# A change to a kernel

A Trainium2 kernel in raw Bass. Each change is traced through the code before it is run; then its result is given, and at the end why.

## The inputs

From the reference program:

~~~python
D_MODEL = 1024
BATCH = 1
SEQ = 256
DEPTH = 2
N_MEM = 256
EPS = 1e-6
Q_BLOCK = 128
FFN_DIM = 2816
A_HEADS = 4
A_Q_LORA = 384
A_KV_LORA = 256
A_NOPE = 128
A_ROPE = 64
A_V = 128
ROPE_BASE = 10000.0
B_HEADS = 4
B_HEAD_DIM = 128
B_WIDTH = B_HEADS * B_HEAD_DIM
B_CONV = 4
B_CHUNK = 128
C_HEADS = 8
C_Q_LORA = 384
C_KV_LORA = 256
C_NOPE = 128
C_V = 128
IDX_HEADS = 8
IDX_DIM = 64
TOPK_MAX = 256
X_HEADS = 4
X_HEAD_DIM = 128
AB_IN = A_Q_LORA + A_KV_LORA + A_ROPE + 3 * B_WIDTH
AB_SPLITS = (A_Q_LORA, A_Q_LORA + A_KV_LORA, A_Q_LORA + A_KV_LORA + A_ROPE,
             A_Q_LORA + A_KV_LORA + A_ROPE + B_WIDTH, A_Q_LORA + A_KV_LORA + A_ROPE + 2 * B_WIDTH)
AB_MIX = A_HEADS * A_V + B_WIDTH
C_IN = C_Q_LORA + C_KV_LORA + IDX_HEADS * IDX_DIM + IDX_DIM + IDX_HEADS
C_SPLITS = (C_Q_LORA, C_Q_LORA + C_KV_LORA, C_Q_LORA + C_KV_LORA + IDX_HEADS * IDX_DIM,
            C_Q_LORA + C_KV_LORA + IDX_HEADS * IDX_DIM + IDX_DIM)
N_EVEN = (DEPTH + 1) // 2
~~~

The reference program's inputs, by name, type and shape:

~~~text
x: float32 [1, 256, 1024]
mem: float32 [1, 256, 1024]
positions: int32 [1, 256]
norm_g: float32 [2, 8, 1024]
mem_norm_g: float32 [2, 1024]
ffn_w_gate: float32 [2, 2, 1024, 2816]
ffn_w_up: float32 [2, 2, 1024, 2816]
ffn_w_down: float32 [2, 2, 2816, 1024]
xa_wq: float32 [2, 1024, 512]
xa_wk: float32 [2, 1024, 512]
xa_wv: float32 [2, 1024, 512]
xa_wo: float32 [2, 512, 1024]
ab_w_in: float32 [1, 1024, 2240]
ab_w_out: float32 [1, 1024, 1024]
mla_cq_g: float32 [1, 384]
mla_ckv_g: float32 [1, 256]
mla_w_uq: float32 [1, 384, 768]
mla_w_ukv: float32 [1, 256, 1024]
ml_conv_w: float32 [1, 4, 512]
ml_conv_b: float32 [1, 512]
ml_wq: float32 [1, 4, 128, 128]
ml_wk: float32 [1, 4, 128, 128]
ml_w_gates: float32 [1, 1536, 8]
ml_b_gates: float32 [1, 8]
ml_gn_g: float32 [1, 512]
ml_skip: float32 [1, 512]
c_w_in: float32 [1, 1024, 1224]
c_w_out: float32 [1, 1024, 1024]
c_cq_g: float32 [1, 384]
c_ckv_g: float32 [1, 256]
c_w_uq: float32 [1, 384, 1024]
c_w_uk: float32 [1, 8, 256, 128]
c_w_uv: float32 [1, 8, 256, 128]
~~~

## The kernel

This version passes the check below. Parts that the changes do not touch are left out, as marked.

~~~python
import numpy as np
import concourse.bass as bass
from concourse import mybir
from contextlib import ExitStack
F32, F32R, I32 = mybir.dt.float32, mybir.dt.float32r, mybir.dt.int32
ALU, ACT, AX = mybir.AluOpType, mybir.ActivationFunctionType, mybir.AxisListType
P = 128
TOK, D, L = 256, 1024, 2
NT, KT = TOK // P, D // P
FF = 2816
PAIRS = FF // (2 * P)
EPS = 1e-6
HD = 128
ROPE, HALF = 64, 32
QL, KVL = 384, 256
# ... lines 16 to 22 left out
RING = 4
# ... lines 24 to 29 left out
def weight_chunks(A):
# ... lines 31 to 35 left out
    def fill(s):
# ... lines 37 to 63 left out
    for name, c0, c1 in AB_COLS[:7]:
# ... lines 65 to 68 left out
    for name, c0, c1 in AB_COLS[7:]:
# ... lines 70 to 94 left out
FILL = {3: (0, 0), 4: (0, 1), 5: (1, 0), 6: (1, 1), 7: (2, 0)}
DSA_SPLITS = {1: "co.1", 3: "co.2", 5: "co.3"}
FILL = {1: "xk0.0", 2: "xk0.1", 3: "xk1.0", 4: "xk1.1", 6: "xv1.0"}
XA_FILL = [["xv0.0", "xv0.1"], ["xv1.1"]]
# ... lines 99 to 103 left out
def bank_uses():
    out = []
    def fill(s):
        if s in FILL:
            out.append(FILL[s])
    def ffn(s):
        fill(s)
        out.extend(f"{w}{s}.{p}{j}" for p in range(PAIRS) for w in "GU" for j in "ab")
    def names(text):
        out.extend(text.split())
    def cross(l, s):
# ... lines 115 to 121 stand in the diff
    ffn(0)
    fill(1)
    names("ab.0 ab.1 ab.2 xm.0 xm.1 vm.0 vm.1 cqT.0 cqT.1 ckvT uqn.0 uqr.0 uqn.1 uqr.1 kT.0 kT.1 v.0 v.1 "
# ... lines 125 to 130 left out
    fill(5)
    names("c.0 c.1 c.2 qi.0 kiT qi.1")
    out.extend(SPARSE.format(*units_of("dsa")).split())
# ... lines 134 to 137 left out
SPARSE = """
    rel0.0 rel0.1 rel1.0 rel1.1 ccqT.0 ccqT.1 cckvT rel0.2 rel0.3 cuq.0.0 rel1.2 rel1.3 cuk.0 cuq.0.1
    score{0} cuk.1 cuv.0.0 score{1} cuq.1.0 pT{0} cuk.2 cuv.1.0 pv{0} score{2} pT{1} cuq.1.1 cuk.3 pv{1} cuv.0.1
    score{3} pT{2} cuv.1.1 pv{2} score{4} pT{3} pv{3} score{5} pT{4} score{6} pv{4} pT{5} score{7} pv{5} pT{6}
# ... lines 142 to 145 left out
FFNS = {0: 0, 3: 1, 4: 2, 7: 3}
# ... lines 147 to 152 left out
def build(nc, A, out):
    ctx = ExitStack()
    with ctx:
        def sb(name, shape, dt=F32):
            return ctx.enter_context(nc.sbuf_tensor(name, shape, dt))
        def sem(name):
            return ctx.enter_context(nc.semaphore(name))
        raw = sb("raw", [P, RAWS, CH])
        w_ring = sb("w_ring", [P, RING, 2, CH], F32R)
        w_hi, w_lo = w_ring[:, :, 0, :], w_ring[:, :, 1, :]
# ... lines 163 to 180 left out
        xcT, ogT = shared[:, 0], shared[:, 1]
        shared_at = nc.sbuf_base - 4 * 2 * 4 * TOK
        g_both = nc.alloc_sbuf_tensor_at("g_both", [P, 2, 2, 2, TOK], F32R, offset=shared_at)
        g_hi, g_lo = g_both[:, 0], g_both[:, 1]
# ... lines 185 to 216 left out
        psum = ctx.enter_context(nc.psum_tensor("psum", [P, 8, 512], F32))
# ... lines 218 to 228 left out
        pT = work[:, 2048:3072].rearrange("p (a h k n) -> p a h k n", a=2, h=2, k=2)
# ... lines 230 to 252 left out
        otmp = mqT
# ... lines 254 to 256 left out
        score = vaug[:, :, :, :].rearrange("p a b c -> p (a b c)")[:, 0:512].rearrange("p (t n) -> p t n", t=NT)
        dmask = xmT[:, :, :].rearrange("p a b -> p (a b)")[:, 0:512].rearrange("p (t n) -> p t n", t=NT)
        chunks = weight_chunks(A)
        C = {c[0]: n for n, c in enumerate(chunks)}
        n_split, n_down, seen_s, seen_d = [], [], 0, 1
# ... lines 262 to 275 left out
        first_hi, first_lo = sem("first_hi"), sem("first_lo")
        split_hi = sem("split_hi")
        split_lo = sem("split_lo")
        down_done = sem("down_done")
# ... lines 280 to 289 left out
        h_hi_done = sem("h_hi_done")
# ... lines 291 to 293 left out
        turned = [sem(f"turned{t}") for t in range(NT)]
        input_done = [sem(f"input_done{t}") for t in range(NT)]
# ... lines 296 to 319 left out
        out_f, out_hi = sem("out_f"), sem("out_hi")
# ... lines 321 to 340 left out
        def size(c):
            parts = chunks[c][1]
            return parts[0].shape[1], sum(part.shape[2] for part in parts)
# ... lines 344 to 382 left out
        def _(sp):
# ... lines 384 to 402 left out
            def load(c, src=None, i=0):
                if n_split[c] > RAWS:
                    sp.wait_ge(split_lo, n_split[c] - RAWS + 3 * TURN * i)
# ... lines 406 to 413 left out
            def load_resident(c):
                sp.wait_ge(*used(c - RING))
# ... lines 416 to 421 left out
            def load_ffn(s):
                l, j = s // 4, (s % 4) // 2
                g, u, d = A['ffn_w_gate'][l, j], A['ffn_w_up'][l, j], A['ffn_w_down'][l, j]
                c0 = C[f"G{s}.0"]
# ... lines 426 to 543 left out
        def _(pe):
            order = iter(tickets)
            def take(name, i=0):
# ... lines 547 to 552 left out
                return psum[:, 4 + n % BANKS, :]
# ... lines 554 to 557 left out
            def weights(c, i=0):
                k, n = size(c)
                pe.wait_ge(split_lo, n_split[c] + 3 * TURN * i)
                return [w[:, c % RING, 0:k * n].rearrange("p (k n) -> p k n", k=k) for w in (w_hi, w_lo)]
            def resident(name):
                c, part = C[RESIDENT[name][0]], RESIDENT[name][1]
                pe.wait_ge(*landed(c))
# ... lines 565 to 572 stand in the diff
                    nc.tensor.matmul(o, wh, a_hi[:, k, :], start=(k == 0), stop=False)
                    nc.tensor.matmul(o, wh, a_lo[:, k, :], start=False, stop=False)
                    last = nc.tensor.matmul(o, wl, a_hi[:, k, :], start=False, stop=(k == KT - 1))
                return last
            def token_terms_by_part(c, o, t, gate=None):
                k_, n = size(c)
# ... lines 579 to 586 stand in the diff
                for k in range(KT):
# ... lines 588 to 595 stand in the diff
                    last = nc.tensor.matmul(o, al, hi[:, k, :], start=False, stop=(k == KT - 1))
                return last
            def first_features(name, s):
                c = C[name]
                pe.wait_ge(split_hi, n_split[c])
                k_, n = size(c)
                hi, lo = (w[:, c % RING, 0:k_ * n].rearrange("p (k n) -> p k n", k=k_) for w in (w_hi, w_lo))
                out_ = take(name)
# ... lines 604 to 612 stand in the diff
                    pe.wait_ge(split_lo, n_split[c])
                    for k in range(KT):
                        last = nc.tensor.matmul(o, lo[:, k, P * j:P * (j + 1)], h_hi[:, k, :], start=False,
                                                stop=(k == KT - 1))
                filled(name, last)
            def feature_major(name, a_hi, a_lo, i=0):
                hi, lo = weights(C[name], i)
                out_ = take(name, i)
                for j in range(2):
                    last = feature_terms(out_[:, TOK * j:TOK * (j + 1)], hi, lo, a_hi, a_lo, j)
                filled(name, last)
            def first_gate(name, s):
                c = C[name]
                pe.wait_ge(*((first_hi, 1) if s == 0 else (split_hi, n_split[c])))
                k_, n = size(c)
# ... lines 628 to 646 stand in the diff
                            filled(f"{name}{'ab'[j]}", last)
            def first_gate_by_tiles(name, s):
                c = C[name]
                hi, lo = weights(c)
                out_ = take(f"{name}a")
                parts = out_.rearrange("p (a n) -> p a n", a=2)
                for t in range(NT):
                    if t:
# ... lines 655 to 662 stand in the diff
                filled(f"{name}a", last)
                out_ = take(f"{name}b")
                for k in range(KT):
                    nc.tensor.matmul(out_[:, :], hi[:, k, P:2 * P], h_both[:, k].rearrange("p a n -> p (a n)"),
                                     start=(k == 0), stop=False)
                    last = nc.tensor.matmul(out_[:, 0:TOK], lo[:, k, P:2 * P], h_hi[:, k, :], start=False,
                                            stop=(k == KT - 1))
                filled(f"{name}b", last)
            def gate_or_up(name, i=0):
                hi, lo = weights(C[name], i)
                for j in range(2):
                    out_ = take(f"{name}{'ab'[j]}", i)
                    o = slice(P * j, P * (j + 1))
                    for k in range(KT):
                        if k:
                            nc.tensor.matmul(out_[:, 0:TOK], lo[:, k, o], h_hi[:, k, :], start=False, stop=False)
                        last = nc.tensor.matmul(out_[:, :], hi[:, k, o], h_both[:, k].rearrange("p a n -> p (a n)"),
                                                start=(k == 0), stop=(k == KT - 1))
# ... lines 681 to 683 left out
            def token_major(name, a_hi, a_lo):
                hi, lo = weights(C[name])
# ... lines 686 to 690 left out
            def fill(s, half, out_=None):
# ... lines 692 to 697 left out
                hi, lo = weights(C[name])
# ... lines 699 to 712 left out
            def mixer_begin(s, names):
# ... lines 714 to 718 left out
                for t in range(NT):
                    for n, name in enumerate(names):
# ... lines 721 to 727 left out
                        hi, lo = weights(C[name])
# ... lines 729 to 731 left out
            def down_half(c, t, half, a_hi, a_lo, first, final):
                hi, lo = weights(c)
                for k in range(2):
                    ah, al = a_hi[:, k, P * t:P * (t + 1)], a_lo[:, k, P * t:P * (t + 1)]
                    for a, w in ((ah, hi), (ah, lo), (al, hi)):
                        last = nc.tensor.matmul(
                            psum[:, 2 * t + half, :], a, w[:, k, 512 * half:512 * (half + 1)],
                            start=(first and k == 0 and a is ah and w is hi),
                            stop=(final and k == 1 and a is al))
                return last
            def down_tile(c, t, a_hi, a_lo, first, final, i=0):
                hi, lo = weights(c, i)
                for k in range(2):
                    ah, al = a_hi[:, k, P * t:P * (t + 1)], a_lo[:, k, P * t:P * (t + 1)]
                    for a, w in ((ah, hi), (ah, lo), (al, hi)):
                        for half in range(2):
                            last = nc.tensor.matmul(
                                psum[:, 2 * t + half, :], a, w[:, k, 512 * half:512 * (half + 1)],
                                start=(first and k == 0 and a is ah and w is hi),
                                stop=(final and k == 1 and a is al))
                return last
            def down(c, a_hi, a_lo, first, i=0):
# ... lines 754 to 759 stand in the diff
                if ready:
                    ready()
                c, a_hi, a_lo = pair[-1]
                down_tile(c, 0, a_hi, a_lo, first and len(pair) == 1, True).then_inc(y0_full, 1)
            def last_downs_1(pair, s, first=False, ready=None):
                for half in range(2):
                    for n, (c, a_hi, a_lo) in enumerate(pair):
# ... lines 767 to 771 left out
                        last = down_half(c, 1, half, a_hi, a_lo, first and n == 0, final)
                        if half:
                            last.then_inc(down_done, 1)
# ... lines 775 to 781 left out
            def input_transposes(s, t, halves=(0, 1)):
# ... lines 783 to 787 left out
                for k in [4 * half + j for half in halves for j in range(4)]:
                    if s == 0 and k == 0:
                        pe.wait_ge(x_load[t], 16)
                    if t and s and k == KT // 2 and s in RAW_INPUT:
                        pe.wait_ge(x_done[t], s)
# ... lines 793 to 799 stand in the diff
                def act_ready(p, i=0):
                    pe.wait_ge(g_lo_done, base + p + 1 + TURN * i)
                def triple(p, i=0):
# ... lines 803 to 805 left out
                    gate_or_up(f"U{s}.{p + 1}", i)
                    act_ready(p, i)
# ... lines 808 to 813 stand in the diff
                        pe.wait_ge(rdiag_done, NT * FFNS[s] + t + 1)
                    if s == 0:
                        pe.wait_ge(mem_split, 2)
                    nc.tensor.matmul(psum[:, 0, 0:TOK], ones[:, :], rdiag, start=True, stop=True)\
                        .then_inc(rbc_full, 1)
                    if s == 0:
                        pe.wait_ge(par_load, 16 * 9)
                        nc.tensor.transpose(psum[:, 1, 0:NP], prow[0:NP, :], ident[0:NP, 0:NP]).then_inc(par_full, 1)
                def memory_transposes():
                    for t in range(NT):
                        pe.wait_ge(xn_done[t], 1)
                    for k in range(KT):
                        for t in range(NT):
                            a = TOK * (k % 2) + P * t
                            last = nc.tensor.transpose(psum[:, k // 2, a:a + P], stage[:, t, P * k:P * (k + 1)],
# ... lines 829 to 862 left out
                down_half(c0, 1, 1, *a0, False, False).then_inc(down_done, 1)
                down_half(c1, 1, 1, *a1, False, True).then_inc(down_done, 1)
# ... lines 865 to 870 left out
            def scores(u):
                kind, t, pair = UNITS[u]
                name = f"score{u}"
                out_ = take(name)
                keys = XK if kind[:2] == "xa" else KTs
                n = P * key_tiles(u)
                for j in range(2):
                    h = 2 * pair + j
                    o = out_[:, TOK * j:TOK * j + n]
                    rot = kind == "mla"
                    last = nc.tensor.matmul(o, QT[:, h, P * t:P * (t + 1)], keys[:, h, 0:n], start=True, stop=not rot)
                    if rot:
                        last = nc.tensor.matmul(o, qrT[:, pair, P * t:P * (t + 1)], krT[:, j, 0:n],
                                                start=False, stop=True)
                filled(name, last)
# ... lines 886 to 889 left out
            def values(u):
# ... lines 891 to 894 left out
                for j in range(2):
                    h = 2 * pair + j
                    for k in range(n):
                        v = (XV[:, k, HD * h:HD * (h + 1)] if kind[:2] == "xa"
                             else V[:, h // 4, k, HD * (h % 4):HD * (h % 4 + 1)])
                        last = nc.tensor.matmul(out_[:, P * j:P * (j + 1)], v, pT[:, u % 2, j, k, :],
# ... lines 901 to 908 left out
            def cross(l, s):
                u0, u1, u2, u3 = units_of(f"xa{l}")
                begin(s)
                first_features(f"xq{l}.0", s)
                feature_major(f"xq{l}.1", h_hi, h_lo)
                ready(f"xq{l}.0")
                scores(u0)
# ... lines 916 to 923 stand in the diff
                prob_transposes(u1)
                scores(u3)
                ready(f"xv{l}.0")
                ready(f"xv{l}.1")
                values(u0)
                values(u1)
                pair = last_rows(f"xo{l}", 2)
                ready(f"pv{u0}")
                last_downs_0(pair, True, ready=lambda: ready(f"pv{u1}"))
                prob_transposes(u2)
                prob_transposes(u3)
                values(u2)
                values(u3)
                ready(f"pv{u2}")
# ... lines 938 to 1060 left out
            down_tile(C["abo.1"], 1, *rows).then_inc(down_done, 1)
# ... lines 1062 to 1076 left out
            hi, lo = weights(C["qi.1"])
# ... lines 1078 to 1115 left out
            def output_rows(i, t):
                ready(f"pv{us[4 * t + i]}")
                last = down_tile(C[f"co.{i}"], t, h_hi[:, 2 * i:2 * i + 2], h_lo[:, 2 * i:2 * i + 2], i == 0, i == 3)
                if t == 1:
                    last.then_inc(down_done, 1)
# ... lines 1121 to 1177 left out
        def _(act):
            done = [0]
            nxt = [0]
# ... lines 1181 to 1184 left out
            def hi_half(c, i=0):
# ... lines 1186 to 1188 left out
                if not isinstance(i, int) and name[0] == "G":
                    act.wait_ge(down_done, n_down[c + 2] - 2 + TURN * i)
                elif c >= RING:
                    s, v = used(c - RING)
                    act.wait_ge(s, v + (0 if s is down_done else 4 * TURN // BANKS) * i)
                if name[:2] in ("xk", "xv"):
# ... lines 1195 to 1198 left out
                    ins.then_inc(split_hi, 1)
                    return
                nc.scalar.activation(w_hi[:, c % RING, 0:k * n], raw[:, raw_of(c), 0:k * n], ACT.Copy)\
                    .then_inc(split_hi, 1)
            def split_to(c):
                while nxt[0] <= min(c, len(chunks) - 1):
                    if chunks[nxt[0]][2]:
                        hi_half(nxt[0])
                    nxt[0] += 1
            def evacuate(name, dst, src=None, func=ACT.Copy, scale=1.0):
                act.wait_ge(*full(name))
                nc.scalar.activation(dst, bank(name) if src is None else src, func, scale=scale)\
                    .then_inc(freed[name][0], 1)
            def square(name, t, src, half=0):
                before = squares[name] - (2 if half == 0 and name[:4] == "post" else 1)
                if before:
                    act.wait_ge(square_done[t], before)
                n = norm_no[name]
                nc.scalar.activation(junk[:, t, 0:src.shape[-1]], src, ACT.Square, accum_out=ss[:, n, t, half:half + 1])\
# ... lines 1218 to 1228 stand in the diff
                square(f"post{s}", t, y[:, t, 512 * half:512 * (half + 1)], half)
            def boundary(s, last):
                fill = s + 1 in FILL
# ... lines 1232 to 1234 left out
                    square_half(s, last, 0, 1)
                if s + 1 == SUBS:
# ... lines 1237 to 1247 stand in the diff
                    split_to(last + 2 + fill)
                    if fill:
                        evacuate_memory(FILL[s + 1])
                    input_hi(s + 1, 1)
                else:
                    if fill or s == 6:
# ... lines 1254 to 1275 left out
            def ffn(s):
                c0, base = C[f"G{s}.0"], FFNS[s] * PAIRS
# ... lines 1278 to 1280 left out
                def act_hi(p, i=0):
                    act.wait_ge(gu_done, base + p + 1 + TURN * i)
                    nc.scalar.activation(g_hi[:, p % 2].rearrange("p a n -> p (a n)"), gu[:, p % 2, :], ACT.Copy)\
                        .then_inc(g_hi_done, 1)
                def triple(p, i=0):
                    c = c0 + 2 + 3 * p
# ... lines 1287 to 1293 left out
                        hi_half(c + 2, i)
                split_to(c0 + 3)
# ... lines 1296 to 1303 stand in the diff
                    act.wait_ge(par_full, 1)
                    nc.scalar.activation(pcol[:, 0:NP], psum[:, 1, 0:NP], ACT.Copy).then_inc(par_done, 1)
# ... lines 1306 to 1312 stand in the diff
                p = PAIRS - 1
                triple(p - 1)
                nxt[0] = c0 + 3 * PAIRS - 1
                silu(p)
                split_to(c0 + 3 * PAIRS)
                act_hi(p)
                boundary(s, C[f"D{s}.{p}"])
            def mem_hi():
                act.wait_ge(mem_full, 1)
                for b in range(4):
                    nc.scalar.activation(m_hi[:, 2 * b:2 * b + 2, :].rearrange("p a n -> p (a n)"), psum[:, b, :],
                                         ACT.Copy).then_inc(mem_hi_done, 1)
            def exps(u):
# ... lines 1326 to 1328 left out
                for j in range(2):
                    n = P * key_tiles(u)
                    src = bank(f"score{u}")[:, TOK * j:TOK * j + n] if xa else s_sb[:, u % 2, j, 0:n]
# ... lines 1332 to 1334 left out
            def prob_copy(u):
                n = key_tiles(u)
                src = bank(f"pT{u}")[:, 0:TOK * n]
                if n == 1:
                    evacuate(f"pT{u}", pT[:, u % 2, :, 0, :], src.rearrange("p (h n) -> p h n", h=2))
                else:
                    evacuate(f"pT{u}", pT[:, u % 2].rearrange("p h k n -> p (h k n)"), src)
# ... lines 1342 to 1353 left out
            def cross(l, s):
                u0, u1, u2, u3 = units_of(f"xa{l}")
                xv = XA_FILL[l]
                split_to(C[xv[0]])
                evacuate(f"xq{l}.0", QT[:, 0:2, :].rearrange("p h n -> p (h n)"))
                split_to(C[xv[0]] + 1)
                evacuate(f"xq{l}.1", QT[:, 2:4, :].rearrange("p h n -> p (h n)"))
                exps(u0)
                exps(u1)
# ... lines 1363 to 1373 stand in the diff
                split_to(C[f"xo{l}.1"] + 1)
                prob_copy(u2)
                prob_copy(u3)
                last = C[f"xo{l}.1"]
                square_half(s, last, 0, 0)
                output_hi(u2)
# ... lines 1380 to 1388 left out
            nc.scalar.activation(w_hi[:, 0, first], raw[:, 0, first], ACT.Copy).then_inc(first_hi, 1)
# ... lines 1390 to 1392 left out
            nc.scalar.activation(w_hi[:, 0, CH // 2:CH], raw[:, 0, CH // 2:CH], ACT.Copy).then_inc(split_hi, 1)
# ... lines 1394 to 1403 left out
            for i, (name, c0, c1) in enumerate(AB_COLS[:3]):
                split_to(C[name] + 2)
                lo, hi = 256 * i, min(c1, QL + KVL)
# ... lines 1407 to 1512 left out
            for i in range(2):
                act.wait_ge(out_hi, i + 1)
# ... lines 1515 to 1572 left out
            prob_copy(us[0])
# ... lines 1574 to 1576 left out
            prob_copy(us[1])
# ... lines 1578 to 1582 left out
            prob_copy(us[2])
            exps(us[3])
            split_to(C["co.1"])
            latent_values(1, 1)
            output_hi(us[2])
            prob_copy(us[3])
# ... lines 1589 to 1596 stand in the diff
            prob_copy(us[5])
            output_hi(us[5])
            exps(us[7])
            prob_copy(us[6])
            square_half(5, C["co.3"], 0, 0)
            square_half(5, C["co.3"], 0, 1)
            output_hi(us[6])
            prob_copy(us[7])
            split_to(C["co.3"] + 1)
            output_hi(us[7])
            boundary(5, C["co.3"])
            cross(1, 6)
            ffn(7)
        def mlstm_and_mla(dve, link, split_to, row_max, normalise, output_lo):
# ... lines 1611 to 1724 left out
            dve.wait_ge(vrstd_done, 1)
            link(nc.vector.tensor_tensor(sm[:, 15, :], sm[:, 15, :], den, ALU.mult))
# ... lines 1727 to 1732 stand in the diff
                    h = 2 * i + j
                    ins = nc.vector.scalar_tensor_tensor(otmp[:, h, :], bank(name)[:, TOK * j:TOK * (j + 1)],
# ... lines 1735 to 1751 stand in the diff
        @block.vector
        def _(dve):
            done = [0]
            nxt = [0]
            def link(ins):
# ... lines 1757 to 1773 stand in the diff
            def split_to(c):
                while nxt[0] <= min(c, len(chunks) - 1):
                    if chunks[nxt[0]][2]:
                        lo_half(nxt[0])
                    nxt[0] += 1
            def scale_rows(name, t, src, dst):
                n = norm_no[name]
                dve.wait_ge(rstd_done[t], n + 1)
# ... lines 1782 to 1793 stand in the diff
            def gained(s, t, halves=(0, 1)):
                for half in halves:
# ... lines 1796 to 1812 left out
            def boundary(s, last):
                fill = s + 1 in FILL
# ... lines 1815 to 1818 left out
                    residual(s, 0)
                if s + 1 == SUBS:
# ... lines 1821 to 1837 stand in the diff
                    gained(s, 1, [1])
                    residual(s, 1)
# ... lines 1840 to 1845 stand in the diff
                    input_lo(s + 1, 0, [0])
                    if s + 1 in MIXERS:
# ... lines 1848 to 1855 left out
                    split_to(last + 2 + fill)
# ... lines 1857 to 1862 left out
            def ffn(s):
                c0, base = C[f"G{s}.0"], FFNS[s] * PAIRS
# ... lines 1865 to 1889 left out
                def triple(p, i=0):
                    c = c0 + 2 + 3 * p
                    gate_scale(p, i)
                    if p:
                        lo_half(c, i)
                    gate_up(p, i)
                    if p:
                        lo_half(c + 1, i)
                    act_lo(p, i)
                    if p:
                        lo_half(c + 2, i)
                if s == 0:
# ... lines 1902 to 1904 left out
                    split_to(c0 + 2)
                    sums("U", 0, up_sum)
                    row_scale(s)
                    mem_lo(0, 2)
# ... lines 1909 to 1917 stand in the diff
                    split_to(c0 + 4)
                dve.wait_ge(rbc_done, FFNS[s] + 1)
                for p in range(PEEL):
                    triple(p)
                split_to(c0 + 4)
# ... lines 1923 to 1927 left out
                nxt[0] = c0 + 3 * PAIRS - 1
                gate_scale(p)
                split_to(nxt[0])
# ... lines 1931 to 1959 left out
            def normalise(u):
                dve.wait_ge(exp_done, u + 1)
                ins = nc.vector.reciprocal(einv[:, u, :], esum[:, u, :])
                if UNITS[u][0][:2] == "xa":
                    ins.then_inc(freed[f"score{u}"][0], 1)
                    dve.wait_ge(*freed[f"score{u}"])
                else:
                    link(ins)
                w = P * key_tiles(u)
                nc.vector.tensor_tensor(p_sb[:, u % 2, :, 0:w], p_sb[:, u % 2, :, 0:w],
                                        einv[:, u, :].unsqueeze(2).to_broadcast([P, 2, w]), ALU.mult)\
                    .then_inc(prob_done, 1)
# ... lines 1972 to 1978 left out
            def cross(l, s):
                u0, u1, u2, u3 = units_of(f"xa{l}")
# ... lines 1981 to 1983 left out
                row_max(u1)
                normalise(u0)
                normalise(u1)
                split_to(C[XA_FILL[l][0]] + 2)
                row_max(u2)
                normalise(u2)
                split_to(C[f"xo{l}.1"])
                output_lo(u0)
# ... lines 1992 to 1999 stand in the diff
                boundary(s, C[f"xo{l}.1"])
            dve.wait_ge(*freed["gains"])
            def first_split(o):
                nc.vector.tensor_tensor(w_lo[:, 0, o], raw[:, 0, o], w_hi[:, 0, o].bitcast(F32), ALU.subtract)\
                    .then_inc(split_lo if o.start else first_lo, 1)
# ... lines 2005 to 2010 left out
            dve.wait_ge(split_hi, 1)
            first_split(slice(CH // 2, CH))
            nxt[0] = 1
# ... lines 2014 to 2109 left out
            def top_mask(t):
                o = (slice(None), t, slice(0, P * (t + 1)))
                link(nc.vector.tensor_scalar(dmask[o], score[o], 0.5 * TAKEN, NEG, ALU.is_gt, ALU.mult))
# ... lines 2113 to 2121 left out
            normalise(us[0])
            row_max(us[1])
            top_rounds(1, range(2, 4))
            normalise(us[1])
            top_rounds(1, range(4, 6))
            row_max(us[2])
# ... lines 2128 to 2143 stand in the diff
            row_max(us[6])
            split_to(C["co.3"])
            output_lo(us[4])
            normalise(us[6])
            row_max(us[7])
            output_lo(us[5])
            normalise(us[7])
# ... lines 2151 to 2154 left out
            boundary(5, C["co.3"])
# ... lines 2156 to 2172 left out
~~~

## The check

Each version is built for the chip and then run in the instruction-level simulator with its race detector on. The run must end, and the outputs must be finite and agree with the reference within bounds. A version can fail by a data race, a semaphore race, a deadlock, NaN or inf, wrong values, a read of memory that it has not written, or a refusal by the build. The simulator fills memory that was never written with NaN and refuses most reads of bytes that still belong to an earlier tile.

## Change 1, to the kernel above

~~~diff
--- before.py
+++ after.py
@@ -115,7 +115,8 @@
         u = units_of(f"xa{l}")
         fill(s)
         xv = XA_FILL[l]
-        out.extend([f"xq{l}.0", f"xq{l}.1", f"score{u[0]}", f"score{u[1]}", xv[0], f"score{u[2]}", f"pT{u[0]}"] +
+        out.extend([f"xq{l}.0", f"xq{l}.1", f"score{u[0]}", f"score{u[1]}"] +
+                   ([f"score{u[2]}", xv[0]] if l else [xv[0], f"score{u[2]}"]) + [f"pT{u[0]}"] +
                    xv[1:] + [f"pT{u[1]}", f"score{u[3]}", f"pv{u[0]}", f"pv{u[1]}",
                     f"pT{u[2]}", f"pT{u[3]}", f"pv{u[2]}", f"pv{u[3]}"])
     out.append("gains")
@@ -565,8 +566,8 @@
                 n0 = sum(a.shape[1] * a.shape[2] for a in chunks[c][1][:part])
                 k, n = chunks[c][1][part].shape[1:3]
                 return w_raw[:, c % RING, n0:n0 + k * n].rearrange("p (k n) -> p k n", k=k)
-            def input_ready(s, t, half):
-                pe.wait_ge(input_done[t], 2 * s + half + 1)
+            def input_ready(s, t, quarter):
+                pe.wait_ge(input_done[t], 4 * s + quarter + 1)
             def feature_terms(o, hi, lo, a_hi, a_lo, j):
                 for k in range(KT):
                     wh, wl = hi[:, k, P * j:P * (j + 1)], lo[:, k, P * j:P * (j + 1)]
@@ -579,8 +580,8 @@
                 pe.wait_ge(split_hi, n_split[c])
                 hi, lo = (w[:, c % RING, 0:k_ * n].rearrange("p (k n) -> p k n", k=k_) for w in (w_hi, w_lo))
                 for k in range(KT):
-                    if gate is not None and k % 4 == 0:
-                        input_ready(gate, t, k // 4)
+                    if gate is not None and k % 2 == 0:
+                        input_ready(gate, t, k // 2)
                     nc.tensor.matmul(o, h_hi[:, k, P * t:P * (t + 1)], hi[:, k, :], start=(k == 0), stop=False)
                     nc.tensor.matmul(o, h_lo[:, k, P * t:P * (t + 1)], hi[:, k, :], start=False, stop=False)
                 pe.wait_ge(split_lo, n_split[c])
@@ -588,8 +589,8 @@
                     nc.tensor.matmul(o, h_hi[:, k, P * t:P * (t + 1)], lo[:, k, :], start=False, stop=(k == KT - 1))
             def token_terms(o, hi, lo, a_hi, a_lo, t, gate=None):
                 for k in range(KT):
-                    if gate is not None and k % 4 == 0:
-                        input_ready(gate, t, k // 4)
+                    if gate is not None and k % 2 == 0:
+                        input_ready(gate, t, k // 2)
                     ah, al = a_hi[:, k, P * t:P * (t + 1)], a_lo[:, k, P * t:P * (t + 1)]
                     nc.tensor.matmul(o, ah, hi[:, k, :], start=(k == 0), stop=False)
                     nc.tensor.matmul(o, ah, lo[:, k, :], start=False, stop=False)
@@ -604,9 +605,9 @@
                 for j in range(2):
                     o = out_[:, TOK * j:TOK * (j + 1)]
                     for k in range(KT):
-                        if j == 0 and k % 4 == 0:
+                        if j == 0 and k % 2 == 0:
                             for t in range(NT):
-                                input_ready(s, t, k // 4)
+                                input_ready(s, t, k // 2)
                         wh = hi[:, k, P * j:P * (j + 1)]
                         nc.tensor.matmul(o, wh, h_hi[:, k, :], start=(k == 0), stop=False)
                         nc.tensor.matmul(o, wh, h_lo[:, k, :], start=False, stop=False)
@@ -628,19 +629,18 @@
                 hi, lo = (w[:, c % RING, 0:k_ * n].rearrange("p (k n) -> p k n", k=k_) for w in (w_hi, w_lo))
                 outs = [take(f"{name}{j}") for j in "ab"]
                 for half in range(2):
-                    for t in range(NT):
-                        input_ready(s, t, half)
                     if half:
                         pe.wait_ge(split_hi, n_split[c])
                     for j in range(2):
                         for k in range(4 * half, 4 * half + 4):
+                            if j == 0 and k % 2 == 0:
+                                for t in range(NT):
+                                    input_ready(s, t, k // 2)
                             nc.tensor.matmul(outs[j][:, :], hi[:, k, P * j:P * (j + 1)],
                                              h_both[:, k].rearrange("p a n -> p (a n)"), start=(k == 0), stop=False)
-                    if s and half == 0:
-                        continue
-                    pe.wait_ge(*((first_lo, 1) if half == 0 else (split_lo, n_split[c])))
+                    pe.wait_ge(*((first_lo, 1) if s == 0 and half == 0 else (split_lo, n_split[c])))
                     for j in range(2):
-                        for k in range(4 * half if s == 0 else 0, 4 * half + 4):
+                        for k in range(4 * half, 4 * half + 4):
                             last = nc.tensor.matmul(outs[j][:, 0:TOK], lo[:, k, P * j:P * (j + 1)], h_hi[:, k, :],
                                                     start=False, stop=(k == KT - 1))
                         if half:
@@ -655,8 +655,8 @@
                         input_transposes(s, t)
                     o = slice(P * t, P * (t + 1))
                     for k in range(KT):
-                        if k % 4 == 0:
-                            input_ready(s, t, k // 4)
+                        if k % 2 == 0:
+                            input_ready(s, t, k // 2)
                         for w in (hi, lo):
                             last = nc.tensor.matmul(parts[:, :, o], w[:, k, 0:P], h_both[:, k, :, o],
                                                     start=(k == 0 and w is hi), stop=(k == KT - 1 and w is lo))
@@ -754,6 +754,24 @@
                 for t in range(NT):
                     last = down_tile(c, t, a_hi, a_lo, first, False, i)
                 last.then_inc(down_done, 1)
+            def down_by_part(c, a_hi, a_lo):
+                k_, n = size(c)
+                hi, lo = (w[:, c % RING, 0:k_ * n].rearrange("p (k n) -> p k n", k=k_) for w in (w_hi, w_lo))
+                pe.wait_ge(split_hi, n_split[c])
+                for t in range(NT):
+                    for k in range(2):
+                        for a in (a_hi, a_lo):
+                            for half in range(2):
+                                nc.tensor.matmul(psum[:, 2 * t + half, :], a[:, k, P * t:P * (t + 1)],
+                                                 hi[:, k, 512 * half:512 * (half + 1)],
+                                                 start=(k == 0 and a is a_hi), stop=False)
+                pe.wait_ge(split_lo, n_split[c])
+                for t in range(NT):
+                    for k in range(2):
+                        for half in range(2):
+                            last = nc.tensor.matmul(psum[:, 2 * t + half, :], a_hi[:, k, P * t:P * (t + 1)],
+                                                    lo[:, k, 512 * half:512 * (half + 1)], start=False, stop=False)
+                last.then_inc(down_done, 1)
             def last_downs_0(pair, first=False, ready=None):
                 for n, (c, a_hi, a_lo) in enumerate(pair[:-1]):
                     down_tile(c, 0, a_hi, a_lo, first and n == 0, False)
@@ -793,7 +811,7 @@
                     ins = nc.tensor.transpose(y[:, t, P * k:P * (k + 1)], src[:, t, P * k:P * (k + 1)], ident[:, :])
                     if (s, t, k) == (0, 0, 0):
                         ins.then_inc(down_done, 1)
-                    if k % 4 == 3:
+                    if k % 2:
                         ins.then_inc(turned[t], 1)
             def ffn(s):
                 base = FFNS[s] * PAIRS
@@ -808,6 +826,8 @@
                     if (s, p) == (0, 0):
                         pe.wait_ge(mem_split, 4)
                         pe.wait_ge(par_done, 1)
+                        down_by_part(C["D0.0"], g_hi[:, 0], g_lo[:, 0])
+                        return
                     down(C[f"D{s}.{p}"], g_hi[:, p % 2], g_lo[:, p % 2], p == 0, i)
                 def row_factors():
                     for t in range(NT):
@@ -916,8 +936,11 @@
                 ready(f"xq{l}.1")
                 scores(u1)
                 xv = XA_FILL[l]
+                if l:
+                    scores(u2)
                 token_major(xv[0], m_hi, m_lo)
-                scores(u2)
+                if not l:
+                    scores(u2)
                 prob_transposes(u0)
                 for name in xv[1:]:
                     token_major(name, m_hi, m_lo)
@@ -1218,11 +1241,11 @@
                     .then_inc(square_done[t], 1)
             def input_hi(s, t, halves=(0, 1)):
                 for k in [4 * half + j for half in halves for j in range(4)]:
-                    if k % 4 == 0:
-                        act.wait_ge(turned[t], 2 * s + k // 4 + 1)
+                    if k % 2 == 0:
+                        act.wait_ge(turned[t], 4 * s + k // 2 + 1)
                     ins = nc.scalar.activation(h_hi[:, k, P * t:P * (t + 1)], y[:, t, P * k:P * (k + 1)], ACT.Copy,
                                                scale=gain(s, k))
-                    if k % 4 == 3:
+                    if k % 2:
                         ins.then_inc(h_hi_done, 1)
             def square_half(s, last, t, half):
                 act.wait_ge(*output_rows(s, t, half))
@@ -1237,11 +1260,11 @@
                     square_half(s, last, 1, 0)
                     square_half(s, last, 1, 1)
                 elif s + 1 not in RAW_INPUT:
+                    split_to(last + 1 + fill)
                     act.wait_ge(x_done[0], s + 1)
                     square(f"pre{s + 1}", 0, x[:, 0, :])
                     square_half(s, last, 1, 0)
                     square_half(s, last, 1, 1)
-                    split_to(last + 1 + fill)
                     input_hi(s + 1, 0)
                     act.wait_ge(x_done[1], s + 1)
                     square(f"pre{s + 1}", 1, x[:, 1, :])
@@ -1296,8 +1319,7 @@
                 if s == 0:
                     mem_hi()
                 nc.scalar.activation(small[:, 23, 0:1], gcol[:, 0:1], ACT.Silu)
-                if s:
-                    split_to(c0 + 4)
+                split_to(c0 + 4)
                 act.wait_ge(rbc_full, FFNS[s] + 1)
                 nc.scalar.activation(rbc, psum[:, 0, 0:TOK], ACT.Copy).then_inc(rbc_done, 1)
                 if s == 0:
@@ -1306,7 +1328,6 @@
                     act.wait_ge(par_done, 1)
                 for p in range(PEEL):
                     triple(p)
-                split_to(c0 + 4)
                 with act.Fori(0, TURNS) as i:
                     for q in range(TURN):
                         triple(PEEL + q, i)
@@ -1363,11 +1384,14 @@
                 split_to(C[xv[0]] + 2)
                 evacuate_memory(xv[0])
                 prob_copy(u0)
+                if l:
+                    prob_copy(u1)
                 exps(u2)
                 split_to(C[f"xo{l}.1"])
                 for name in xv[1:]:
                     evacuate_memory(name)
-                prob_copy(u1)
+                if not l:
+                    prob_copy(u1)
                 output_hi(u0)
                 output_hi(u1)
                 exps(u3)
@@ -1589,8 +1613,8 @@
             exps(us[4])
             split_to(C["co.2"])
             output_hi(us[3])
+            prob_copy(us[4])
             exps(us[5])
-            prob_copy(us[4])
             split_to(C["co.3"])
             exps(us[6])
             output_hi(us[4])
@@ -1727,6 +1751,11 @@
             nc.vector.tensor_tensor(hh, hh, groups(sm[:, 15, :]), ALU.mult).then_inc(hn_done, 1)
             dve.wait_ge(og_done, 1)
             def gated(i):
+                h = 2 * i
+                nc.vector.tensor_tensor(otmp[:, h:h + 2, :], otmp[:, h:h + 2, :], ogT[:, h:h + 2, :], ALU.mult)\
+                    .then_inc(out_hi, 1)
+                dve.wait_ge(out_hi, i + 1)
+            def normed(i):
                 name = f"hnT.{i}"
                 dve.wait_ge(*full(name))
                 for j in range(2):
@@ -1735,17 +1764,16 @@
                                                          pcol[:, GN + h:GN + h + 1], xcT[:, h, :], ALU.mult, ALU.add)
                 ins.then_inc(freed[name][0], 1)
                 dve.wait_ge(*freed[name])
-                nc.vector.tensor_tensor(otmp[:, 2 * i:2 * i + 2, :], otmp[:, 2 * i:2 * i + 2, :],
-                                        ogT[:, 2 * i:2 * i + 2, :], ALU.mult).then_inc(out_hi, 1)
-                dve.wait_ge(out_hi, i + 1)
             def gated_lo(i):
                 output_counts[0] += 1
                 dve.wait_ge(o_hi_done, output_counts[0])
                 nc.vector.tensor_tensor(h_lo[:, 4 + 2 * i:6 + 2 * i, :], otmp[:, 2 * i:2 * i + 2, :],
                                         h_hi[:, 4 + 2 * i:6 + 2 * i, :].bitcast(F32), ALU.subtract).then_inc(out_f, 1)
+            normed(0)
             gated(0)
+            normed(1)
+            gated_lo(0)
             gated(1)
-            gated_lo(0)
             gated_lo(1)
             split_to(C["abo.3"])
         output_counts = [0]
@@ -1757,17 +1785,18 @@
                 done[0] += 1
                 ins.then_inc(dve_chain, 1)
                 dve.wait_ge(dve_chain, done[0])
-            def lo_half(c, i=0):
+            def lo_half(c, i=0, j0=0, j1=None):
                 k, n = size(c)
                 dve.wait_ge(split_hi, n_split[c] + 3 * TURN * i)
                 name = chunks[c][0]
                 if name[:2] in ("xk", "xv"):
-                    for j in range(KT):
+                    for j in range(j0, KT if j1 is None else j1):
                         o = slice(n * j, n * (j + 1))
                         ins = nc.vector.scalar_tensor_tensor(w_lo[:, c % RING, o], raw[:, raw_of(c), o],
                                                              mem_gain(name, j), w_hi[:, c % RING, o].bitcast(F32),
                                                              ALU.mult, ALU.subtract)
-                    ins.then_inc(split_lo, 1)
+                    if j1 is None:
+                        ins.then_inc(split_lo, 1)
                     return
                 nc.vector.tensor_tensor(w_lo[:, c % RING, 0:k * n], raw[:, raw_of(c), 0:k * n],
                                         w_hi[:, c % RING, 0:k * n].bitcast(F32), ALU.subtract).then_inc(split_lo, 1)
@@ -1782,12 +1811,13 @@
                 return nc.vector.tensor_scalar(dst, src, rstd[:, n, t:t + 1], None, ALU.mult)
             def input_lo(s, t, halves=(0, 1)):
                 for k in [4 * half + j for half in halves for j in range(4)]:
-                    if k % 4 == 0:
-                        dve.wait_ge(h_hi_done, 4 * s + (2 * t + k // 4 if s else t + k // 4 * 2) + 1)
+                    if k % 2 == 0:
+                        before = 4 * t + k // 2 if s else 4 * (k // 4) + 2 * t + k % 4 // 2
+                        dve.wait_ge(h_hi_done, 8 * s + before + 1)
                     o = (slice(None), k, slice(P * t, P * (t + 1)))
                     ins = nc.vector.scalar_tensor_tensor(h_lo[o], y[:, t, P * k:P * (k + 1)], gain(s, k),
                                                          h_hi[o].bitcast(F32), ALU.mult, ALU.subtract)
-                    if k % 4 == 3:
+                    if k % 2:
                         ins.then_inc(input_done[t], 1)
             def input_rows(s, t):
                 scale_rows(f"pre{s}", t, x[:, t, :], xn[:, t, :]).then_inc(xn_done[t], 1)
@@ -1821,17 +1851,17 @@
                     gained(s, 1)
                     residual(s, 1)
                 elif s + 1 not in RAW_INPUT:
+                    split_to(last + 1 + fill)
                     input_rows(s + 1, 0)
                     gained(s, 1)
                     residual(s, 1)
                     input_lo(s + 1, 0)
-                    split_to(last + 1 + fill)
                     input_rows(s + 1, 1)
                     split_to(last + 2 + fill)
                     input_lo(s + 1, 1)
                 elif s != 4:
                     gained(s, 1, [0])
-                    if s in (1, 5):
+                    if s in (1, 2, 5):
                         split_to(last + 2)
                     if s == 6:
                         input_lo(s + 1, 0)
@@ -1840,6 +1870,8 @@
                     for half in range(2):
                         for t in (1,) if s == 6 else range(NT):
                             input_lo(s + 1, t, [half])
+                        if s == 3 and half == 0:
+                            split_to(last + 2)
                     split_to(last + 2 + fill)
                 else:
                     gained(s, 1, [0])
@@ -1909,9 +1941,10 @@
                     split_to(c0 + 3)
                     mem_lo(2, 4)
                 else:
-                    split_to(c0 + 2)
+                    split_to(c0 + 1)
                     row_scale(s)
                     sums("G", 0, gs)
+                    split_to(c0 + 2)
                     split_to(c0 + 3)
                     sums("U", 0, up_sum)
                 if s:
@@ -1992,8 +2025,15 @@
                 output_lo(u1)
                 row_max(u3)
                 normalise(u3)
-                split_to(C[f"xo{l}.1"] + 1)
+                c = C[f"xo{l}.1"] + 1
+                if s + 1 in FILL:
+                    lo_half(c, j1=5)
+                else:
+                    split_to(c)
                 output_lo(u2)
+                if s + 1 in FILL:
+                    lo_half(c, j0=5)
+                    nxt[0] = c + 1
                 gained(s, 0, [0])
                 output_lo(u3)
                 gained(s, 0, [1])
@@ -2128,16 +2168,16 @@
             output_lo(us[0])
             top_rounds(1, range(6, rounds))
             normalise(us[2])
+            split_to(C["co.0"])
             output_lo(us[1])
             top_mask(1)
             row_max(us[3])
-            split_to(C["co.0"])
             normalise(us[3])
             output_lo(us[2])
             row_max(us[4])
             split_to(C["co.1"])
+            normalise(us[4])
             output_lo(us[3])
-            normalise(us[4])
             row_max(us[5])
             split_to(C["co.2"])
             normalise(us[5])
~~~

### Trace

**1. The hunks, in order.**
- `bank_uses` and PE `cross`: for l=1, `score{u2}` comes before `xv[0]`.
- `input_ready`, `token_terms*`, `first_features` and the two first-gate helpers: gating by pairs of k, with `input_done[t]` at 4 per sublayer.
- `first_gate`: low-part matmuls run per half for every s.
- `down_by_part`: D0.0 on banks 0-3, high weights first.
- `input_transposes`, `input_hi`, `input_lo`: `turned`, `h_hi_done` and `input_done` increment every two k.
- Boundaries: `split_to(last + 1 + fill)` moves earlier on ACT and DVE; extra DVE splits at s=2 and s=3.
- `ffn`: ACT `split_to(c0 + 4)` moves ahead of rbc; DVE splits are staged.
- ACT `cross(1)`: `prob_copy(u1)` moves before `exps(u2)`.
- Sparse part: `prob_copy(us[4])`, `normalise(us[4])` and the co.0 split move.
- mLSTM: `gated` is divided into `normed` and `gated`.
- `lo_half` gains j0 and j1.

**2. Cross order, l=1.** The question is whether the ticket list and the code agree. List: xq.0, xq.1, s0, s1, s2, xv, pT0, pT1, s3, pv0, pv1. PE issues s1, `if l: scores(u2)`, `token_major(xv[0])`, pT0, pT1, s3, in the same order. With four banks (`4 + n % BANKS`, psum has eight), s2 takes xq.0's bank, which ACT frees at its first evacuation. pT0 and pT1 take the s0 and s1 banks, freed by `normalise(u0)` and `normalise(u1)`, which DVE runs before `row_max(u2)`. s3 takes s2's bank, freed by `normalise(u2)` after `exps(u2)`. ACT's `prob_copy(u1)` needs only pT1, which PE issues before s3. No cycle forms.

**3. Semaphore counts.** One tile has odd k = 1, 3, 5, 7, so `turned[t]` rises by 4 per sublayer. `input_hi` waits `4 * s + k // 2 + 1`: at s=0, 1, 2, 3, 4; at s=1, k=0, 5; at s=7, k=6, 32. `h_hi_done` rises by 8. For s>0, tile 1, k=4, the wait is 8s+4+2+1 = 8s+7, the seventh increment in tile order. For s=0 the formula is half-major: half 0 tile 1 k=2 gives 0+2+1+1 = 4, the fourth increment if ACT runs half 0 of both tiles first, the order the old formula also encoded. `input_done[t]` gives 4s+1..4s+4, as `input_ready` asks. The numbers close.

**4. What a pair increment exposes in PSUM.** The write is `nc.tensor.transpose(y[:, t, P * k:P * (k + 1)], ...)`. One k is 128 fp32 = 512 bytes. A bank is 2 KiB, so k=0..3 of one tile fill one bank and k=4..7 the next; `square_half` slices y by the same 512 columns, and the downs write `psum[:, 2 * t + half, :]`. The question is what PE does after `turned[t]` becomes 4s+1.

At k=1, `if k % 2: ins.then_inc(turned[t], 1)` fires. PE holds no wait before k=2 and k=3: the printed loop waits only at s=0, k=0 and at k=4 in the RAW_INPUT case. It therefore writes columns 256..511 of that bank. ACT, released by `turned[t] >= 4 * s + 1`, reads columns 0..127 and then 128..255 of that bank, on all 128 partitions. Before the change the increment stood at k%4==3, so the whole bank was written before ACT touched it.

The Trainium skill's PSUM page states that a TensorE write and a ScalarE access to the same bank and quadrant at once raise PSUM_COLLISION even at disjoint columns, and that guarding must be by bank, not address. No semaphore orders transposes k=2 and 3 against ACT's activations for k=0 and 1. The same holds for k=6 and 7 against k=4 and 5, on both tiles, at s=0.

**5. ACT against DVE in the same bank.** After k=1, ACT increments `h_hi_done`; `input_lo` then reads `y[:, t, 0:128]` on DVE. ACT goes on to k=2, reading `y[:, t, 256:384]` of that same bank once `turned` allows. Previously DVE waited for four k, so ACT had moved to the next bank. The PSUM page counts ScalarE read with VectorE read as a collision too. DVE can also read k=0 while PE still writes k=3. This is a second unordered pair from the same change.

**6. `first_gate`.** For s>0, half 0 now adds `lo[k=0..3] * h_hi`, and half 1 adds k=4..7. `start` is set only at k=0 of each j, so each bank is cleared once. The wait becomes `split_lo, n_split[c]` at half 0. At s=2 DVE reaches that split before `input_lo`, the order s=1 already had; at s=3 it comes after half 0, which needs no PE gate result. FILL holds 2, 3 and 4, so the three boundaries share the fill setting. The ACT lines that supply split_hi there are left out.

**7. `down_by_part`.** For each t, banks 2t and 2t+1 start at `k == 0 and a is a_hi`, and every later matmul has start False. Terms: hi·hi, lo·hi, then hi·lo for both k, the complete set. `mem_split >= 4` and `par_done` stand before it, so banks 0-3 have been drained, and the function's single `down_done` increment matches `down`.

**8. `lo_half` in parts.** c = `xo{l}.1` + 1. At l=0, s=2, `FILL[3]` is "xk1.0", so the j branch is taken: j 0..4 without an increment, then 5..7 with one. `nxt[0] = c + 1` follows the earlier `split_to(C[f"xo{l}.1"])`. At s=6 no FILL[7] exists and `split_to(c)` runs. One increment either way.

**9. mLSTM and sparse moves.** `normed(i)` ends with a wait on `freed[name]`, so `gated(i)` reads finished otmp rows; `gated_lo(0)` needs only ACT's first output, released by out_hi 1. In the sparse part, `normalise(us[4])` precedes `output_lo(us[3])`, so pT4 can be made before ACT's earlier `prob_copy(us[4])`; score5 takes pv2's bank, released by `output_lo(us[2])` above it. DVE's earlier co.0 split needs ACT's split before `exps(us[3])`; those lines are left out.

**10. ACT `split_to(c0 + 4)` at s=0.** Chunk c0+4 reuses G0's ring slot. G0's matmuls do not depend on rbc, and DVE has done `split_to(c0 + 2)` before `row_scale`. No cycle is visible.

**11. Weighing.** Counts, bank tickets and start flags agree. The fault met first is step 4: from the first input transposes on, PE writes a PSUM bank that ACT is already released to read, with step 5 adding DVE. No printed line orders them. The bytes are disjoint, so values would survive a check by address alone; a check by bank should report it. The forecast is a data race of the bank-conflict kind, with doubt resting on whether the detector works by bank.

Verdict before the run: it fails with a data race (chance of passing: 42 in 100).

### Result

The version failed with a data race.

~~~text
PsumBankConflict: PSUM bank conflict (core 0): Activation READ(psum) and the earlier PE WRITE(psum) both use PSUM bank 0, partitions 0-31, and nothing orders them: the earlier instruction is PE instruction #5 and engine Activation is only synchronized with PE instructions through #3.
Prior Instruction I-977 :  PE Matmult out=[dt.float32@psum_set+384:[[4096, 128], [1, 128]]] in=[dt.float32@ident_set:[[128, 128], [1, 128]], dt.float32@x_state_set+384:[[2048, 128], [1, 128]]] start_tensor_calc=True stop_tensor_calc=True is_transpose=True tile_size=(128, 128) tile_position=(0, 0)  update:S[turned0]++1
Current Instruction I-6599 : ACT Activation wait:S[turned0]>=1 out=[dt.float32r@h_both_set:[[4096, 128], [1, 128]]] in=[dt.float32@psum_set:[[4096, 128], [1, 128]], 0, dt.float32@gcol_set:[[128, 128], [1, 1]], 0] func=ActivationFunctionType.Copy 
~~~

## Trying a fix

Step 4 found it: PE #5 is tile 0's transpose at k=3 (psum offset 384), and Activation I-6599 reads k=0 in bank 0 once turned0 reaches 1, set at k=1 by PE #3. Step 5's ACT and DVE pair needs h_hi_done by bank too; `input_done` can stay by pairs.

~~~diff
--- before.py
+++ after.py
@@ -812,5 +812,5 @@
                     if (s, t, k) == (0, 0, 0):
                         ins.then_inc(down_done, 1)
-                    if k % 2:
+                    if k % 4 == 3:
                         ins.then_inc(turned[t], 1)
             def ffn(s):
@@ -1242,9 +1242,9 @@
             def input_hi(s, t, halves=(0, 1)):
                 for k in [4 * half + j for half in halves for j in range(4)]:
-                    if k % 2 == 0:
-                        act.wait_ge(turned[t], 4 * s + k // 2 + 1)
+                    if k % 4 == 0:
+                        act.wait_ge(turned[t], 2 * s + k // 4 + 1)
                     ins = nc.scalar.activation(h_hi[:, k, P * t:P * (t + 1)], y[:, t, P * k:P * (k + 1)], ACT.Copy,
                                                scale=gain(s, k))
-                    if k % 2:
+                    if k % 4 == 3:
                         ins.then_inc(h_hi_done, 1)
             def square_half(s, last, t, half):
@@ -1812,7 +1812,6 @@
             def input_lo(s, t, halves=(0, 1)):
                 for k in [4 * half + j for half in halves for j in range(4)]:
-                    if k % 2 == 0:
-                        before = 4 * t + k // 2 if s else 4 * (k // 4) + 2 * t + k % 4 // 2
-                        dve.wait_ge(h_hi_done, 8 * s + before + 1)
+                    if k % 4 == 0:
+                        dve.wait_ge(h_hi_done, 4 * s + (2 * t + k // 4 if s else t + k // 4 * 2) + 1)
                     o = (slice(None), k, slice(P * t, P * (t + 1)))
                     ins = nc.vector.scalar_tensor_tensor(h_lo[o], y[:, t, P * k:P * (k + 1)], gain(s, k),
~~~

Each engine now hands on a whole bank: PE after k=3 or 7, then ACT after the same four blocks. The totals return to two per tile for `turned` and four per sublayer for `h_hi_done`. DVE still posts four `input_done` per tile, matching PE's pair gates. The remaining risk is a second fault hidden by this early stop, in the moved splits or the left-out lines around the boundaries and in `cross`. Chance of passing: 77 in 100.

The patched version passed the check.

The patched version passes, so bank-wide hand-offs from PE to ACT and from ACT to DVE are enough for the check; it was not run on a chip. The patch cures the fault and keeps the `input_done` pairs. It gives up the overlap inside a bank that the finer `turned` and `h_hi_done` counts allowed. No run tested the `h_hi_done` hunks without the `turned` ones.

## Why change 1 failed

The deciding rule is on the Trainium skill's PSUM page: two engines must be kept apart by bank and 32-partition quadrant, disjoint columns included. Before the change, `turned[t]` rose only at `k % 4 == 3`, after the last write to a bank, and `h_hi_done` rose there too.

A chip is exposed too. The page reports PSUM_COLLISION, status 1004 and mostly wrong data for colliding readers where the accesses overlap in time. Whether they overlap in this kernel was not run.

The trace in hindsight. The forecast of the trace was right, and step 4 decided it. The result settles step 11's doubt: the detector reports disjoint columns of one bank, and its message names the bank and partitions 0-31. Step 5's ACT and DVE pair was not reported; the patched version lacks it, since DVE waits for an `h_hi_done` raised at `k % 4 == 3`. Steps 7, 8, 9 and 10 rest partly on left-out lines: what `mem_split` counts, the chunk following `xo0.1`, the body of `output_lo`, and `used`. The patched version keeps those edits and passes the simulator.

To carry over. When a change makes a semaphore between two engines that use PSUM finer, reads against reads included, check that something still orders their accesses to each bank and 32-partition quadrant that both touch, because disjoint columns there do not keep two engines apart.
